# A change to a kernel

A Trainium2 kernel in raw Bass. Each change is traced through the code before it is run; then its result is given, and at the end why.

## The inputs

From the reference program:

~~~python
D_MODEL = 1024
BATCH = 1
SEQ = 256
DEPTH = 2
DEC_BATCH = 8
DEC_SEQ = 1
PAST_LEN = 2048
PAGE_SIZE = 128
N_AB_LAYERS = (DEPTH + 1) // 2
N_C_LAYERS = DEPTH // 2
CHUNK = 64
GLA_HEADS = 4
GLA_DK = D_MODEL // 2 // GLA_HEADS
GLA_DV = D_MODEL // GLA_HEADS
GLA_KEY = GLA_HEADS * GLA_DK
GLA_VAL = GLA_HEADS * GLA_DV
GLA_RANK = 16
GLA_NORMALIZER = 16.0
SSD_INNER = D_MODEL
SSD_HEADDIM = 64
SSD_HEADS = SSD_INNER // SSD_HEADDIM
SSD_STATE = 128
SSD_GROUPS = 2
SSD_CONV = 4
SSD_CONV_DIM = SSD_INNER + 2 * SSD_GROUPS * SSD_STATE
HG_EXPAND = 128
HG_HEADS = D_MODEL // HG_EXPAND
HG_F = HG_HEADS * HG_EXPAND
HG_I = D_MODEL
HG_DI = HG_I // HG_HEADS
N_EXPERTS = 16
N_GROUPS = 4
EXPERTS_PER_GROUP = N_EXPERTS // N_GROUPS
TOP_K = 2
D_FF_EXPERT = 512
ALPHA = (2 * DEPTH) ** 0.25
BETA = (8 * DEPTH) ** -0.25
EPS = 1e-5
AB_SPLITS = (GLA_KEY, GLA_KEY, GLA_VAL, GLA_VAL, GLA_RANK, SSD_INNER, SSD_CONV_DIM, SSD_HEADS)
AB_IN = sum(AB_SPLITS)
C_IN = sum(C_SPLITS)
~~~

The reference program's inputs, by name, type and shape:

~~~text
x_prompt: float32 [1, 256, 1024]
x_sample: float32 [8, 1, 1024]
state_gla: float32 [1, 8, 4, 128, 256]
state_ssd: float32 [1, 8, 16, 128, 64]
state_conv: float32 [1, 8, 3, 1536]
state_hgrn: float32 [1, 8, 8, 128, 128]
w_in_ab: float32 [1, 1024, 5664]
w_gk2: float32 [1, 16, 512]
b_gk2: float32 [1, 512]
gla_norm_w: float32 [1, 256]
conv_w: float32 [1, 4, 1536]
conv_b: float32 [1, 1536]
dt_bias: float32 [1, 16]
a_log: float32 [1, 16]
d_skip: float32 [1, 16]
ssd_norm_w: float32 [1, 1024]
w_out_ab: float32 [1, 2048, 1024]
w_in_c: float32 [1, 1024, 4096]
lower_bounds: float32 [2, 1024]
hg_norm_w: float32 [1, 128]
w_out_c: float32 [1, 1024, 1024]
router_w: float32 [1024, 16]
router_bias: float32 [16]
w_gate: float32 [2, 16, 1024, 512]
w_up: float32 [2, 16, 1024, 512]
w_down: float32 [2, 16, 512, 1024]
ln1_w: float32 [2, 1024]
ln1_b: float32 [2, 1024]
ln2_w: float32 [2, 1024]
ln2_b: float32 [2, 1024]
~~~

## The kernel

This version passes the check below. Parts that the changes do not touch are left out, as marked.

~~~python
from contextlib import ExitStack
import concourse.bass as bass
from concourse import mybir
F32 = mybir.dt.float32
ALU = mybir.AluOpType
ACT = mybir.ActivationFunctionType
AX = mybir.AxisListType.X
P = 128
D = 1024
DC = D // P
NP = 256
NB = 8
T = NP + NB
# ... lines 14 to 16 left out
C = 64
# ... lines 18 to 23 left out
HEAD_SCALE = 128 ** -0.5
# ... lines 25 to 28 left out
DR = 64
NORM_GLA, NORM_SSD, NORM_HG = 256, 512, 128
BIG = 1.0e30
V_BGK, V_GLAN, V_SSDN, V_LN1W, V_LN1B, V_LN2W, V_LN2B, V_HGN, V_LB = 0, 4, 6, 14, 30, 46, 62, 78, 79
V_N = 95
Q0, K0, VV0, G0, Z0, XS0, B0, C0 = 0, 4, 8, 16, 24, 32, 40, 42
AB_CHUNKS = 44
def trunk_program(nc, ins, outs):
# ... lines 37 to 40 left out
    with ExitStack() as ctx:
# ... lines 42 to 44 left out
        def sem(name):
            if name not in sems:
                sems[name] = ctx.enter_context(nc.semaphore(name))
            return sems[name]
        bank = [ctx.enter_context(nc.psum_tensor(f"bank{i}", [P, 512], F32)) for i in range(8)]
        ring = sb("ring", [P, SLOTS, SLOT_W])
        xT = sb("xT", [P, DC, T])
        A = sb("A", [P, AB_CHUNKS, T])
        W = sb("W", [P, 10880])
        ident = sb("ident", [P, P])
# ... lines 55 to 57 left out
        cols = sb("cols", [P, V_N])
        router = sb("router", [P, DC, E_N])
        rbias = sb("rbias", [P, E_N])
        small = sb("small", [16, 4])
        dskip = sb("dskip", [P, 8])
        lbc = sb("lbc", [P, 3, 8])
# ... lines 64 to 70 left out
        def area(base, *shape):
            n = 1
            for s in shape:
                n *= s
            assert base + n <= W.shape[1]
            v = W[:, base:base + n]
            if len(shape) == 2:
                v = v.rearrange("p (a b) -> p a b", a=shape[0])
            if len(shape) == 3:
                v = v.rearrange("p (a b c) -> p a b c", a=shape[0], b=shape[1])
            return v
# ... lines 82 to 85 left out
        def states(n, heads):
            return ring[:, n % SLOTS, :].rearrange("p (b h v) -> p b h v", b=HALF, h=heads)
        def state_fills(n0, heads, src):
            return [(states(n0 + i, heads).rearrange("p b h v -> p (b h) v"),
# ... lines 90 to 96 stand in the diff
        fills += state_fills(SSD_ST0, 16, state_ssd)
        for g in range(4):
            fills.append((chunks(len(fills), 16), w_out_ab[0, :, g * 256:g * 256 + 256].rearrange("(c p) n -> p c n", p=P)))
        MOE_SLOTS = 3 * E_N
        C_IN0 = MOE0 + MOE_SLOTS
        HG_ST0 = C_IN0 + 8
        C_OUT0 = HG_ST0 + 2
        MOE1 = C_OUT0 + 2
        slot = chunks
# ... lines 106 to 117 left out
        class Steps:
            def __init__(self, eng, name):
                self.eng, self.sem, self.n = eng, sem(name), 0
            def add(self, ins):
                ins.then_inc(self.sem, 1)
                self.n += 1
            def settle(self):
                self.eng.wait_ge(self.sem, self.n)
            def run(self, ins):
                self.add(ins)
                self.settle()
        def stage_end(eng, k):
            eng.sem_inc(sem("stage_ended"), 1)
            eng.wait_ge(sem("stage_ended"), 4 * k)
        def gathered(eng, copy, i, g):
            eng.wait_ge(sem("gather_ready"), 2 * g + (i + 1))
# ... lines 134 to 139 stand in the diff
            def last_reader(n):
                if n < GLA_ST0:
                    return "in0_ready", 4 * (n + 1)
# ... lines 143 to 148 left out
                if n < C_IN0:
# ... lines 150 to 156 left out
            def fill(n, dst, src):
                if n >= SLOTS:
                    name, value = last_reader(n - SLOTS)
                    sp.wait_ge(sem(name), value)
                sp.dma_start(dst, src).then_inc(sem(f"slot_filled{n % SLOTS}"), 16)
            def fill_experts(n0, layer):
                for i, (src, k) in enumerate(pair_views(layer, 0)):
                    fill(n0 + i, slot(n0 + i, k), src)
                with sp.Fori(1, PAIRS) as pair:
                    for i, (src, k) in enumerate(pair_views(layer, pair)):
                        sp.wait_ge(sem(MOE_READ[i // 2]), PAIRS * layer + pair)
                        sp.dma_start(slot(n0 + i, k), src).then_inc(sem(f"slot_filled{(n0 + i) % SLOTS}"), 16)
            def fill_over(layer):
                sp.wait_ge(sem("over_known"), layer + 1)
                flag = sp.value_load(over[0:1, 0:1], min_val=0, max_val=1)
                with sp.If(flag > 0):
                    for name in MOE_READ:
                        sp.wait_ge(sem(name), PAIRS * (layer + 1))
                    with sp.Fori(0, E_N) as e:
                        sp.wait_ge(sem("over_read"), E_N * layer + e + 1)
                        for i, (src, k) in enumerate(expert_views(layer, bass.ds(e, 1))):
                            sp.dma_start(slot(i, k), src).then_inc(sem(f"over_filled{i}"), 16)
                    sp.wait_ge(sem("over_read"), E_N * (layer + 1) + 1)
                if layer == 0:
# ... lines 181 to 204 stand in the diff
        wgk = area(9676, 512)[0:16, :]
        lrT = area(10188, T)[0:16, :]
        gkg = sb("gkg", [P, 4, T])
# ... lines 208 to 211 left out
        xtm = area(0, 2, D)
# ... lines 213 to 226 left out
        def head_area(h):
            b = 3072 * (h % 2)
            names = {}
            for i, n in enumerate(["G", "E1", "E2", "EL", "EG", "QD"]):
                names[n] = area(b + 256 * i, NP)
            names["ktm"] = area(b + 1536, NC, P)
            names["vtm"] = area(b + 2048, NC, 256)
            names["vdec"] = area(b + 1536, 256)[DR:DR + NB, :]
            names["kmask"] = area(b + 2048, NB, P)[DR:DR + NB, :, :]
            return names
# ... lines 237 to 240 left out
        def decode_state(layer, h, b):
            n0, heads = (HG_ST0, 8) if layer else (GLA_ST0, 4)
# ... lines 243 to 245 left out
        def slot_ready(eng, n):
            eng.wait_ge(sem(f"slot_filled{n % SLOTS}"), 16 * (n // SLOTS + 1))
# ... lines 248 to 264 left out
        dtT = sb("dtT", [16, 3, T])
        @block.gpsimd
        def _(pool):
# ... lines 268 to 286 left out
            pool.sem_inc(sem("consts_made"), 1)
            def gated_states(layer, nh, dv, dst_p, gates, wcol, between):
                H0, J = 4 * layer, dv // P
# ... lines 290 to 293 left out
                for h in range(nh):
# ... lines 295 to 297 left out
                    pool.dma_start(dst_p[0, 0, h], ST[:, h % 2, NC - 1, 0:dv]).then_inc(
# ... lines 299 to 305 left out
                for i in range(2):
                    pool.wait_ge(sem(f"heads_prompt_state_stored{i}"), 16 * (H0 + nh) // 2)
# ... lines 308 to 317 left out
            def store_states(n0, heads, dst, name):
                for i in range(2):
                    pool.dma_start(dst[0, HALF * i:HALF * (i + 1)].rearrange("b h k v -> k (b h) v"),
                                   states(n0 + i, heads).rearrange("p b h v -> p (b h) v")).then_inc(sem(name), 16)
            pool.wait_ge(sem("convout_ready"), 3)
            pool.dma_start(conv_p[0, 0], convout[5:8, :]).then_inc(sem("conv_stored"), 16)
            pool.dma_start(conv_s[0, :, 2], convout[8:16, :]).then_inc(sem("conv_stored"), 16)
# ... lines 325 to 338 left out
            def expert_start(layer):
                for j in range(2):
                    st.add(pool.tensor_copy(xg[:, j, :, PCAP:CAP], xT[:, :, NP:T]))
                st.settle()
                pool.sem_inc(sem("decode_inputs"), 1)
                st.run(pool.tensor_scalar(xacc[:, :, :], xT[:, :, :], ALPHA, None, ALU.mult))
                pool.sem_inc(sem("moe_residual"), 1)
            stage_end(pool, 3)
# ... lines 347 to 353 stand in the diff
            stage_end(pool, 6)
            stage_end(pool, 7)
            expert_start(1)
            stage_end(pool, 8)
# ... lines 358 to 360 left out
        def _(pe):
            pe.sem_inc(sem("over_read"), 1)
            pe.wait_ge(sem("consts_made"), 1)
            pe.wait_ge(sem("x_loaded"), 32)
            for c in range(DC):
# ... lines 366 to 407 stand in the diff
                per = 512 // dv
                F = NB // per
                F0 = 16 * layer
                def turn(h):
                    hb, n = head_area(h), H0 + h
# ... lines 413 to 420 left out
                    for j, rows in enumerate([ka(h)] + [va(h, j) for j in range(J)]):
                        tr = pe.matmul(bank[2][DR:DR + NB, j * P:(j + 1) * P], rows[:, NP:T], ident[:, :], start=True,
                                       stop=True)
                    tr.then_inc(sem("heads_v_turned"), 1)
# ... lines 425 to 431 left out
                    for c in range(NC):
                        s = slice(c * C, (c + 1) * C)
                        tr = pe.transpose(bank[3][0:C, c * P:(c + 1) * P], hb["EL"][:, s], ident[:, :])
                    tr.then_inc(sem("heads_k_turned"), 1)
                def update(h):
                    hb = head_area(h)
                    pe.wait_ge(sem("heads_kv_copied"), 3 * (H0 + h) + 3)
# ... lines 439 to 442 left out
                def decode(h, half):
                    hb, n = head_area(h), H0 + h
# ... lines 445 to 453 left out
                def outputs(h):
                    hb, n = head_area(h), H0 + h
# ... lines 456 to 494 left out
            def decays_token_major():
                pe.wait_ge(sem("dt_ready"), 1)
# ... lines 497 to 591 left out
            def out_project(n0, groups, kc, srcs, tag):
                m = 0
                per = DC // groups
                for g in range(groups):
                    slot_ready(pe, n0 + g)
                    w = slot(n0 + g, kc)
                    for i in range(per):
# ... lines 599 to 601 left out
                        mm.then_inc(sem(tag + "_ready"), 1)
# ... lines 603 to 612 left out
            def experts(n0, layer):
# ... lines 614 to 619 left out
                for b in range(2):
                    for c in range(DC):
                        tr = pe.transpose(bank[4 + 2 * b + c // 4][:, (c % 4) * P:(c % 4 + 1) * P],
                                          xT[:, c, b * P:(b + 1) * P], ident[:, :])
                        if c % 4 == 3:
                            tr.then_inc(sem("xtm_turned"), 1)
# ... lines 626 to 644 left out
                for q in range(8):
# ... lines 646 to 650 left out
                    pe.transpose(bank[4 + q % 4][:, NP:T], WS2[0:NB, 2 * q:2 * q + 2, :].rearrange("p e s -> p (e s)"),
                                 ident[0:NB, 0:NB]).then_inc(sem("pt_turned"), 1)
                pe.wait_ge(sem("pt_copied"), 8 * (layer + 1))
                pe.wait_ge(sem("decode_inputs"), layer + 1)
                with pe.Fori(0, PAIRS) as pair:
# ... lines 656 to 670 left out
                    for f in range(4):
                        tr = pe.transpose(bank[0][:, f * P:(f + 1) * P], hid[:, f * P:(f + 1) * P], ident[:, :])
                    tr.then_inc(sem("moe_turned"), 1)
# ... lines 674 to 697 left out
                with pe.If(flag > 0):
                    pe.wait_ge(sem("over_gates"), layer + 1)
                    for b in range(2):
                        tr = pe.transpose(bank[7][0:16, b * P:(b + 1) * P], rt[:, 6, b, :], ident[:, :])
                    tr.then_inc(sem("over_turned"), 1)
# ... lines 703 to 730 left out
            def out_chunks(c):
                return A[:, (VV0 + c) if c < 8 else (XS0 + c - 8), :]
            out_project(AB_OUT0, 4, 16, out_chunks, "out0")
            norm_sums(0, xT)
            stage_end(pe, 4)
# ... lines 736 to 756 stand in the diff
            out_project(C_OUT0, 2, 8, lambda c: A[:, 16 + c, :], "out1")
            norm_sums(2, xT)
            stage_end(pe, 7)
            experts(MOE1, 1)
            norm_sums(3, xacc)
            stage_end(pe, 8)
            for b, n in enumerate((P, P, NB)):
                for c in range(DC):
                    tr = pe.transpose(bank[2 * b + c // 4][0:n, (c % 4) * P:(c % 4 + 1) * P], xT[:, c, b * P:b * P + n],
                                      ident[:, :])
                    if c % 4 == 3:
                        tr.then_inc(sem("y_turned"), 1)
        @block.scalar
# ... lines 770 to 777 stand in the diff
            rows(V_GLAN, 2, gla_norm_w.rearrange("o (r p) -> (o r) p", p=P))
            rows(V_SSDN, 8, ssd_norm_w.rearrange("o (r p) -> (o r) p", p=P))
            for r, v in ((V_LN1W, ln1_w), (V_LN1B, ln1_b), (V_LN2W, ln2_w), (V_LN2B, ln2_b)):
                rows(r, 16, v.rearrange("o (r p) -> (o r) p", p=P))
            rows(V_HGN, 1, hg_norm_w)
            rows(V_LB, 16, lower_bounds.rearrange("o (r p) -> (o r) p", p=P))
            load(crows[0:24, :], state_conv[0].rearrange("b j n -> (b j) n"), "vectors_loaded")
            load(crows[24:28, :], conv_w[0], "vectors_loaded")
            load(crows[28:29, :], conv_b, "vectors_loaded")
            load(wgk[:, :], w_gk2[0], "vectors_loaded")
            load(router[:, :, :], router_w.rearrange("(c p) e -> p c e", p=P), "vectors_loaded")
            load(wsmall[:, :, 0:16], w_in_ab[0, :, 3072:3088].rearrange("(c p) n -> p c n", p=P), "vectors_loaded")
            load(wsmall[:, :, 16:32], w_in_ab[0, :, 5648:5664].rearrange("(c p) n -> p c n", p=P), "vectors_loaded")
            load(small[:, 0:1], dt_bias.rearrange("o h -> h o"), "vectors_loaded")
            load(small[:, 1:2], a_log.rearrange("o h -> h o"), "vectors_loaded")
            load(rbias[:, :], router_bias.rearrange("(o e) -> o e", o=1).to_broadcast([P, E_N]), "vectors_loaded")
            for i in range(2):
                load(dskip[64 * i:64 * i + 64, :],
                     d_skip.rearrange("o (j i) -> o i j", i=2)[:, i, :].to_broadcast([64, 8]), "vectors_loaded")
            st = Steps(act, "act_steps")
            for c in range(0, DC, 2):
# ... lines 799 to 847 stand in the diff
                    for i in range(NC // per):
                        act.copy(hb["vtm"][0:C, per * i:per * (i + 1), 0:dv],
                                 bank[i][0:C, :].rearrange("p (c v) -> p c v", v=dv)).then_inc(sem("heads_kv_copied"), 1)
                    if per == NC:
                        act.sem_inc(sem("heads_kv_copied"), 1)
                    act.wait_ge(sem("heads_k_turned"), (H0 + h) + 1)
                    act.copy(hb["ktm"][0:C, :, :], bank[3][0:C, :].rearrange("p (c k) -> p c k", k=P)).then_inc(
                        sem("heads_kv_copied"), 1)
                def squares(h):
                    act.wait_ge(sem("heads_out_copied"), (H0 + h) + 1)
                    o = A[:, (VV0 + 2 * h if layer == 0 else 16 + h):(VV0 + 2 * h if layer == 0 else 16 + h) + J, :]
# ... lines 859 to 866 stand in the diff
                between()
                for h in range(nh):
                    if h + 1 < nh:
# ... lines 870 to 876 stand in the diff
                act.sem_inc(sem("heads_roots"), 1)
            def copy_decays():
                act.wait_ge(sem("tm_ready"), 1)
                t = bank[7]
                st.add(act.copy(s_tm[:, :, :], t[:, 0:64].rearrange("p (a h) -> p a h", h=16)))
                st.add(act.copy(s_dd[0:NB, :], t[0:NB, 64:80]))
                st.add(act.copy(s_el[:, :, :], t[:, 80:112].rearrange("p (a h) -> p a h", h=16)))
# ... lines 884 to 892 stand in the diff
            act.wait_ge(sem("w_diff"), 1)
            st.add(act.activation(s_w[:, :, :], s_w[:, :, :], ACT.Exp))
            st.add(act.activation(s_el[:, :, :], s_el[:, :, :], ACT.Exp))
            st.settle()
            act.sem_inc(sem("w_exp"), 1)
            for g in range(2):
# ... lines 899 to 919 left out
                st.run(act.activation(s_sq[:, :, :], A[:, XS0 + 4 * g:XS0 + 4 * g + 4, :], ACT.Square,
                                      scale=NORM_SSD ** -0.5))
# ... lines 922 to 933 left out
            def experts(layer):
# ... lines 935 to 941 left out
                for i in range(4):
                    act.wait_ge(sem("xtm_turned"), 4 * layer + i + 1)
                    act.copy(xtm[:, i // 2, (i % 2) * 512:(i % 2 + 1) * 512], bank[4 + i][:, :]).then_inc(
                        sem("xtm_copied"), 1)
                gathered(act, act.copy, 0, GATHERS * layer)
                for q in range(8):
                    act.wait_ge(sem("pt_turned"), 8 * layer + q + 1)
                    act.copy(PT[:, q, :], bank[4 + q % 4][:, 0:T]).then_inc(sem("pt_copied"), 1)
                if layer == 0:
                    act.sem_inc(sem("y_copied0"), 1)
                with act.Fori(0, PAIRS) as pair:
                    p = pair + PAIRS * layer
                    act.wait_ge(sem("moe_gate"), p + 1)
                    act.activation(hid, bank[0][:, :], ACT.Silu).then_inc(sem("moe_silu"), 1)
                    gathered(act, act.copy, 0, pair + (GATHERS * layer + 1))
                    act.wait_ge(sem("moe_turned"), p + 1)
                    act.copy(hT, bank[0][:, :]).then_inc(sem("hT_copied"), 1)
                    act.wait_ge(sem("moe_down"), p + 1)
                    act.copy(Y[:, 0:512], bank[4][:, :]).then_inc(sem("y_copied0"), 1)
                act.wait_ge(sem("over_known"), layer + 1)
                flag = act.value_load(over[0:1, 0:1], min_val=0, max_val=1)
                with act.If(flag > 0):
                    with act.Fori(0, E_N) as e:
# ... lines 965 to 967 left out
                        act.copy(ogb, bank[6][:, 0:NP]).then_inc(sem("over_spread_copied"), 1)
                        for f in range(4):
                            act.wait_ge(sem("over_gu"), 4 * x + f + 1)
                            act.wait_ge(sem("over_hidden"), 4 * x + f + 1)
                            act.activation(og[:, f % 2, :], bank[f % 2][:, 0:NP], ACT.Silu).then_inc(sem("over_silu"), 1)
# ... lines 973 to 975 left out
                        act.sem_inc(sem("over_silu"), 4 * E_N)
            squares(0)
            stage_end(act, 4)
# ... lines 979 to 998 stand in the diff
            stage_end(act, 7)
            experts(1)
            squares(3)
            stage_end(act, 8)
            yrows = area(0, 3, D)
            for b, n in enumerate((P, P, NB)):
                for i in range(2):
                    act.wait_ge(sem("y_turned"), 2 * b + i + 1)
                    st.run(act.copy(yrows[0:n, b, i * 512:(i + 1) * 512], bank[2 * b + i][0:n, :]))
# ... lines 1008 to 1013 left out
        def _(dve):
            st = Steps(dve, "dve_steps")
            def tt(out, a, b, op):
                st.run(dve.tensor_tensor(out, a, b, op))
            for c in range(1, DC, 2):
# ... lines 1019 to 1062 stand in the diff
            st.run(dve.scalar_tensor_tensor(dtT[:, 0, :], dtT[:, 0, :], 0.0, dtT[:, 1, :], ALU.max, ALU.add))
            st.run(dve.tensor_scalar(dtT[:, 2, :], dtT[:, 0, :], small[:, 2:3], None, ALU.mult))
            for c in range(NCS):
                s = slice(c * CS, (c + 1) * CS)
                st.add(dve.tensor_tensor_scan(dtT[:, 1, s], ones[0:16, 0:CS], dtT[:, 2, s], 0.0, ALU.mult, ALU.add))
# ... lines 1068 to 1075 stand in the diff
                F0 = 16 * layer
                v4 = lambda t: t.rearrange("p (c t) -> p c t", t=C)
                def prep(h):
                    hb = head_area(h)
                    st.run(dve.tensor_tensor_scan(hb["G"], restart[:, :], ga(h)[:, 0:NP], 0.0, ALU.mult, ALU.add))
                    G4 = v4(hb["G"])
                    st.add(dve.tensor_tensor(v4(hb["E1"]), G4, G4[:, :, C // 2 - 1:C // 2].to_broadcast([P, NC, C]),
                                             ALU.subtract))
                    st.add(dve.tensor_tensor(v4(hb["EL"]), G4[:, :, C - 1:C].to_broadcast([P, NC, C]), G4, ALU.subtract))
                    st.settle()
                    dve.sem_inc(sem("heads_g_scanned"), 1)
                def prods(h):
                    hb = head_area(h)
                    dve.wait_ge(sem("heads_exps"), (H0 + h) + 1)
                    q, k = qa(h), ka(h)
                    st.add(dve.scalar_tensor_tensor(hb["E1"], q[:, 0:NP], scale, hb["E1"], ALU.mult, ALU.mult))
                    st.add(dve.tensor_tensor(hb["E2"], k[:, 0:NP], hb["E2"], ALU.mult))
                    st.add(dve.tensor_tensor(hb["EL"], k[:, 0:NP], hb["EL"], ALU.mult))
                    st.add(dve.scalar_tensor_tensor(hb["QD"], q[:, 0:NP], scale, hb["EG"], ALU.mult, ALU.mult))
                    st.settle()
                    dve.sem_inc(sem("heads_prepared"), 1)
                def decode_rows(h):
                    hb, n = head_area(h), H0 + h
# ... lines 1099 to 1106 left out
                def mask(h):
                    dve.wait_ge(sem("heads_scores_ready"), (H0 + h) + 1)
# ... lines 1109 to 1112 left out
                def states(h):
                    hb, n = head_area(h), H0 + h
# ... lines 1115 to 1136 left out
                def finish(h):
                    dve.wait_ge(sem("heads_out_ready"), (H0 + h) + 1)
                    o = oa(h)
                    st.add(dve.tensor_copy(o[:, :, 0:NP], bank[5][:, 0:J * NP].rearrange("p (j t) -> p j t", j=J)))
                    st.add(dve.tensor_copy(o[:, :, NP:T], bank[4][:, 256:256 + J * NB].rearrange("p (j b) -> p j b", j=J)))
                    st.settle()
                    dve.sem_inc(sem("heads_out_copied"), 1)
                def norm(h):
                    dve.wait_ge(sem("heads_square_sums"), (H0 + h) + 1)
# ... lines 1146 to 1153 stand in the diff
                for h in range(nh):
                    states(h)
                    decode(h, 0)
                    if h + 1 < nh:
                        prods(h + 1)
# ... lines 1159 to 1162 left out
                    if h + 2 < nh:
# ... lines 1164 to 1168 left out
                st.run(dve.reciprocal(gall, gall))
                for h in range(nh):
                    st.add(dve.tensor_tensor(oa(h), oa(h), ga(h).rearrange("p (o t) -> p o t", o=1).to_broadcast([P, J, T]),
# ... lines 1172 to 1178 stand in the diff
            dve.wait_ge(sem("w_exp"), 1)
            st.run(dve.tensor_tensor(s_w[:, :, :], s_w[:, :, :], s_tm[:, 2:4, :], ALU.mult))
            for g in range(2):
# ... lines 1182 to 1251 left out
            def add_out(tag):
                for m in range(DC):
                    dve.wait_ge(sem(tag + "_ready"), m + 1)
# ... lines 1255 to 1358 left out
            def experts(layer):
# ... lines 1360 to 1382 left out
                with dve.If(flag > 0):
# ... lines 1384 to 1386 left out
                    with dve.Fori(0, E_N) as e:
                        x = E0 + e
                        dve.tensor_copy(osel, ident[0:16, bass.ds(e, 1)].to_broadcast([16, P])).then_inc(sem("over_sel"), 1)
# ... lines 1390 to 1409 left out
            layer_norm(0, xT, V_LN1W, V_LN1B)
            stage_end(dve, 4)
            route(0)
# ... lines 1413 to 1432 stand in the diff
            stage_end(dve, 7)
            route(1)
            experts(1)
            layer_norm(3, xacc, V_LN2W + 8, V_LN2B + 8)
            stage_end(dve, 8)
_INS = ['x_prompt', 'x_sample', 'state_gla', 'state_ssd', 'state_conv', 'state_hgrn', 'w_in_ab', 'w_gk2', 'b_gk2',
        'gla_norm_w', 'conv_w', 'conv_b', 'dt_bias', 'a_log', 'd_skip', 'ssd_norm_w', 'w_out_ab', 'w_in_c',
# ... lines 1440 to 1443 left out
def kernel(**inputs):
# ... lines 1445 to 1449 left out
    for name in _INS:
        a = np.ascontiguousarray(inputs[name])
        arrays[f"in_{name}"] = a
        ins.append(nc.dram_tensor(f"in_{name}", a.shape, mybir.dt.from_np(a.dtype), kind="ExternalInput").ap())
    for i, shape in enumerate(_OUTS):
        outs.append(nc.dram_tensor(f"out_{i}", shape, F32, kind="ExternalOutput").ap())
# ... lines 1456 to 1458 left out
~~~

## The check

Each version is built for the chip and then run in the instruction-level simulator with its race detector on. The run must end, and the outputs must be finite and agree with the reference within bounds. A version can fail by a data race, a semaphore race, a deadlock, NaN or inf, wrong values, a read of memory that it has not written, or a refusal by the build. The simulator fills memory that was never written with NaN and refuses most reads of bytes that still belong to an earlier tile.

## Change 1, to the kernel above

~~~diff
--- before.py
+++ after.py
@@ -90,7 +90,12 @@
                      src[0, HALF * i:HALF * (i + 1)].rearrange("b h k v -> k (b h) v")) for i in range(2)]
         AB_IN0, GLA_ST0, SSD_ST0, AB_OUT0, MOE0 = 0, 11, 13, 15, 19
         fills = []
-        ab_cols = [g * 512 for g in range(6)] + [3088 + g * 512 for g in range(5)]
+        ab_cols = [4112, 4624, 5136, 3088, 3600, 0, 512, 1024, 1536, 2048, 2560]
+        ab_order = [c for first, n in ((XS0, 12), (Z0, 8), (Q0, 4), (K0, 4), (VV0, 8), (G0, 8))
+                    for c in range(first, first + n)]
+        c_groups = [2, 3, 0, 1, 4, 5, 6, 7]
+        c_order = [4 * g + i for g in c_groups for i in range(4)]
+        conv_place = [G0 + i for i in range(8)] + [VV0 + 4 + i for i in range(4)]
         for c0 in ab_cols:
             fills.append((chunks(len(fills), 8), w_in_ab[0, :, c0:c0 + 512].rearrange("(c p) n -> p c n", p=P)))
         fills += state_fills(GLA_ST0, 4, state_gla)
@@ -134,6 +139,11 @@
             copy(xg.rearrange("p j c s -> p c j s")[:, 4 * i:4 * i + 4, :, 0:PCAP],
                  bank[2 + i][:, 0:8 * PCAP].rearrange("p (c j s) -> p c j s", c=4, j=2)).then_inc(
                 sem(f"xg_copied{i}"), 1)
+        xrows = area(0, 3, D)
+        vrows = area(3072, P)
+        crows = area(3200, 12 * P)
+        wsmall = area(4736, 8, 32)
+        convout = area(4992, 12 * P)
         MOE_READ = ("moe_gate", "moe_up", "moe_down")
         @block.sync
         def _(sp):
@@ -181,24 +191,20 @@
                     with sp.If(flag < 1):
                         for i in range(3):
                             sp.sem_inc(sem(f"over_filled{i}"), 16 * E_N)
+            sp.dma_start(xrows[:, 0:2, :], x_prompt[0].rearrange("(b p) d -> p b d", p=P)).then_inc(sem("x_loaded"), 16)
+            sp.dma_start(xrows[0:NB, 2, :], x_sample.rearrange("b o d -> (b o) d")).then_inc(sem("x_loaded"), 16)
             for n, (dst, src) in enumerate(fills):
                 fill(n, dst, src)
             fill_experts(MOE0, 0)
             fill_over(0)
-            for g in range(8):
-                fill(C_IN0 + g, slot(C_IN0 + g, 8), w_in_c[0, :, g * 512:g * 512 + 512].rearrange("(c p) n -> p c n", p=P))
+            for i, g in enumerate(c_groups):
+                fill(C_IN0 + i, slot(C_IN0 + i, 8), w_in_c[0, :, g * 512:g * 512 + 512].rearrange("(c p) n -> p c n", p=P))
             for i, (dst, src) in enumerate(state_fills(HG_ST0, 8, state_hgrn)):
                 fill(HG_ST0 + i, dst, src)
             for g in range(2):
                 fill(C_OUT0 + g, slot(C_OUT0 + g, 8), w_out_c[0, :, g * 512:g * 512 + 512].rearrange("(c p) n -> p c n", p=P))
             fill_experts(MOE1, 1)
             fill_over(1)
-        xrows = area(0, 3, D)
-        vrows = area(3072, P)
-        crows = area(3200, 12 * P)
-        wsmall = area(4736, 8, 32)
-        convout = area(4992, 12 * P)
-        cacc = area(6528, 2, T)
         convc = area(7056, 12, 29)
         gka = area(7564, 4, T)
         gkz = area(8620, 4, T)
@@ -347,7 +353,7 @@
             stage_end(pool, 4)
             expert_start(0)
             stage_end(pool, 5)
-            pool.wait_ge(sem("hg_prepared"), 1)
+            pool.wait_ge(sem("in1_copied"), 32)
             gated_states(1, 8, 128, hg_p, lambda h, j: A[:, 24 + h, :], V_HGN, lambda h: None)
             pool.wait_ge(sem("heads_out_ready"), 12)
             store_states(HG_ST0, 8, hg_s, "hg_stored")
@@ -366,42 +372,50 @@
                 for b, n in enumerate((P, P, NB)):
                     tr = pe.transpose(bank[c][:, b * P:b * P + n], xrows[0:n, b, c * P:(c + 1) * P], ident[0:n, 0:n])
                 tr.then_inc(sem("xT_turned"), 1)
-            pe.wait_ge(sem("vectors_loaded"), 16 * 21)
             pe.wait_ge(sem("xT_copied"), 8)
-            pe.transpose(bank[0][:, 0:V_N], vrows[0:V_N, :], ident[0:V_N, 0:V_N]).then_inc(sem("vectors_turned"), 1)
-            for m in range(12):
-                tr = pe.transpose(bank[1][:, m * 29:(m + 1) * 29], crows[0:29, m * P:(m + 1) * P], ident[0:29, 0:29])
-            tr.then_inc(sem("vectors_turned"), 1)
-            pe.wait_ge(sem("xT_copied"), 8)
-            pe.wait_ge(sem("vectors_copied"), 2)
-            m = 0
-            for g in range(11):
-                slot_ready(pe, AB_IN0 + g)
-                w = slot(AB_IN0 + g, 8)
-                for i in range(4):
-                    if m >= 4:
-                        pe.wait_ge(sem(f"in0_copied{m % 2}"), (m - 4) // 2 + 1)
+            def turn_vectors():
+                pe.wait_ge(sem("vectors_loaded"), 16 * 21)
+                pe.transpose(bank[4][:, 0:V_N], vrows[0:V_N, :], ident[0:V_N, 0:V_N])
+                for m in range(12):
+                    tr = pe.transpose(bank[4][:, V_N + m * 29:V_N + (m + 1) * 29], crows[0:29, m * P:(m + 1) * P],
+                                      ident[0:29, 0:29])
+                tr.then_inc(sem("vectors_turned"), 1)
+            def turn_conv_rows(i):
+                pe.transpose(bank[5 + i // 4][0:16, (i % 4) * P:(i % 4 + 1) * P], A[:, XS0 + i, NP - 8:T],
+                             ident[:, :]).then_inc(sem("conv_turned"), 1)
+            def project_small():
+                pe.wait_ge(sem("vectors_copied"), 1)
+                pe.wait_ge(sem("convout_ready"), 3)
+                for i in range(2):
                     for c in range(DC):
-                        mm = pe.matmul(bank[m % 4][:, 0:T], w[:, c, i * P:(i + 1) * P], xT[:, c, :],
+                        mm = pe.matmul(bank[4 + i][0:16, 0:T], wsmall[:, c, 16 * i:16 * i + 16], xT[:, c, :],
                                        start=(c == 0), stop=(c == DC - 1))
-                    mm.then_inc(sem("in0_ready"), 1)
-                    m += 1
-            for i in range(2):
-                for c in range(DC):
-                    mm = pe.matmul(bank[4 + i][0:16, 0:T], wsmall[:, c, 16 * i:16 * i + 16], xT[:, c, :],
-                                   start=(c == 0), stop=(c == DC - 1))
-                mm.then_inc(sem("small_ready"), 1)
-            pe.wait_ge(sem("in0_copied0"), 22)
-            pe.wait_ge(sem("in0_copied1"), 22)
-            pe.wait_ge(sem("small_copied"), 2)
-            for m in range(12):
-                tr = pe.transpose(bank[5 + m // 4][0:16, (m % 4) * P:(m % 4 + 1) * P], A[:, XS0 + m, NP - 8:T],
-                                  ident[:, :])
-                if m % 4 == 3:
-                    tr.then_inc(sem("conv_turned"), 1)
-            for h in range(4):
-                mm = pe.matmul(bank[h][:, 0:T], wgk[:, h * P:(h + 1) * P], lrT[:, :], start=True, stop=True)
-                mm.then_inc(sem("gk_ready"), 1)
+                    mm.then_inc(sem("small_ready"), 1)
+            def project_gates():
+                pe.wait_ge(sem("small_copied"), 2)
+                for h in range(4):
+                    pe.matmul(bank[4 + h][:, 0:T], wgk[:, h * P:(h + 1) * P], lrT[:, :], start=True, stop=True
+                              ).then_inc(sem("gk_ready"), 1)
+            def project(n0, groups, name, extra):
+                m = 0
+                for g in range(groups):
+                    slot_ready(pe, n0 + g)
+                    w = slot(n0 + g, 8)
+                    for i in range(4):
+                        if m >= 4:
+                            pe.wait_ge(sem(name + "_copied"), m - 3)
+                        for job in extra.get(m, []):
+                            job()
+                        for c in range(DC):
+                            mm = pe.matmul(bank[m % 4][:, 0:T], w[:, c, i * P:(i + 1) * P], xT[:, c, :],
+                                           start=(c == 0), stop=(c == DC - 1))
+                        mm.then_inc(sem(name + "_ready"), 1)
+                        m += 1
+            extra = {m: [lambda i=m - 4: turn_conv_rows(i)] for m in range(4, 16)}
+            extra[8].append(turn_vectors)
+            extra[26] = [project_small]
+            extra[29] = [project_gates]
+            project(AB_IN0, 11, "in0", extra)
             stage_end(pe, 1)
             def gated_heads(layer, nh, dv, qa, ka, va, between):
                 H0, J = 4 * layer, dv // P
@@ -736,21 +750,8 @@
             experts(MOE0, 0)
             norm_sums(1, xacc)
             stage_end(pe, 5)
-            m = 0
-            for g in range(8):
-                slot_ready(pe, C_IN0 + g)
-                w = slot(C_IN0 + g, 8)
-                for i in range(4):
-                    if m >= 4:
-                        pe.wait_ge(sem(f"in1_copied{m % 2}"), (m - 4) // 2 + 1)
-                    for c in range(DC):
-                        mm = pe.matmul(bank[m % 4][:, 0:T], w[:, c, i * P:(i + 1) * P], xT[:, c, :],
-                                       start=(c == 0), stop=(c == DC - 1))
-                    mm.then_inc(sem("in1_ready"), 1)
-                    m += 1
-            pe.wait_ge(sem("hg_prepared"), 1)
-            pe.wait_ge(sem("in1_copied0"), 16)
-            pe.wait_ge(sem("in1_copied1"), 16)
+            project(C_IN0, 8, "in1", {})
+            pe.wait_ge(sem("in1_copied"), 32)
             gated_heads(1, 8, 128, lambda h: A[:, h, :], lambda h: A[:, 32 + h, :], lambda h, j: A[:, 16 + h, :],
                         lambda: None)
             stage_end(pe, 6)
@@ -770,8 +771,6 @@
         def _(act):
             def load(dst, src, name):
                 act.dma_start(dst, src, allow_slow_non_contiguous=True).then_inc(sem(name), 16)
-            load(xrows[:, 0:2, :], x_prompt[0].rearrange("(b p) d -> p b d", p=P), "x_loaded")
-            load(xrows[0:NB, 2, :], x_sample.rearrange("b o d -> (b o) d"), "x_loaded")
             def rows(r, n, v):
                 load(vrows[r:r + n, :], v, "vectors_loaded")
             rows(V_BGK, 4, b_gk2.rearrange("o (r p) -> (o r) p", p=P))
@@ -799,49 +798,51 @@
                 act.wait_ge(sem("xT_turned"), c + 1)
                 st.run(act.copy(xT[:, c, :], bank[c][:, 0:T]))
                 act.sem_inc(sem("xT_copied"), 1)
-            act.wait_ge(sem("vectors_turned"), 1)
-            st.run(act.copy(cols[:, :], bank[0][:, 0:V_N]))
-            act.sem_inc(sem("vectors_copied"), 1)
-            st.run(act.activation(small[:, 2:3], small[:, 1:2], ACT.Exp))
-            act.wait_ge(sem("lb_diff"), 1)
-            st.run(act.activation(lbc[:, 0, :], lbc[:, 2, :], ACT.Tanh, scale=0.5))
-            act.sem_inc(sem("lb_tanh"), 1)
-            for m in range(0, AB_CHUNKS, 2):
-                act.wait_ge(sem("in0_ready"), m + 1)
-                act.copy(A[:, m, :], bank[m % 4][:, 0:T]).then_inc(sem("in0_copied0"), 1)
-            act.wait_ge(sem("in0_copied0"), 22)
-            act.wait_ge(sem("in0_copied1"), 22)
-            act.wait_ge(sem("conv_turned"), 3)
-            for a0 in (G0, Z0):
-                st.run(act.activation(A[:, a0:a0 + 8, :], A[:, a0:a0 + 8, :], ACT.Silu))
-            for m in range(12):
-                act.wait_ge(sem("conv_done"), m + 1)
-                act.activation(A[:, XS0 + m, :], cacc[:, m % 2, :], ACT.Silu).then_inc(sem("conv_silu"), 1)
-            act.wait_ge(sem("conv_silu"), 12)
-            for h in range(4):
-                act.wait_ge(sem("gk_ready"), h + 1)
-                st.run(act.activation(gkz[:, h, :], bank[h][:, 0:T], ACT.Identity, bias=cols[:, V_BGK + h:V_BGK + h + 1]))
-            st.run(act.activation(gka[:, :, :], gkz[:, :, :], ACT.Abs))
-            st.run(act.activation(gka[:, :, :], gka[:, :, :], ACT.Exp, scale=-1.0))
-            st.run(act.activation(gka[:, :, :], gka[:, :, :], ACT.Ln, bias=1.0))
-            act.wait_ge(sem("small_copied"), 2)
-            st.run(act.activation(dtT[:, 0, :], dtT[:, 0, :], ACT.Identity, bias=small[:, 0:1]))
-            st.run(act.activation(dtT[:, 1, :], dtT[:, 0, :], ACT.Abs))
-            st.run(act.activation(dtT[:, 1, :], dtT[:, 1, :], ACT.Exp, scale=-1.0))
-            st.run(act.activation(dtT[:, 1, :], dtT[:, 1, :], ACT.Ln, bias=1.0))
-            act.sem_inc(sem("gates_ln"), 1)
+            def exps(layer, h):
+                hb, n = head_area(h), 4 * layer + h
+                act.wait_ge(sem("heads_g_scanned"), n + 1)
+                st.add(act.activation(hb["E2"], hb["E1"], ACT.Exp, scale=-1.0))
+                st.add(act.activation(hb["EG"], hb["G"], ACT.Exp))
+                st.add(act.activation(hb["EL"], hb["EL"], ACT.Exp))
+                st.settle()
+                act.activation(hb["E1"], hb["E1"], ACT.Exp).then_inc(sem("heads_exps"), 1)
+                act.wait_ge(sem("heads_exps"), n + 1)
+            def small_exp():
+                act.wait_ge(sem("vectors_copied"), 1)
+                act.activation(small[:, 2:3], small[:, 1:2], ACT.Exp).then_inc(sem("a_exp"), 1)
+            def bound_tanh():
+                act.wait_ge(sem("lb_diff"), 1)
+                act.activation(lbc[:, 0, :], lbc[:, 2, :], ACT.Tanh, scale=0.5).then_inc(sem("lb_tanh"), 1)
+            def conv_silu(i):
+                act.wait_ge(sem("conv_done"), i + 1)
+                act.wait_ge(sem("conv_turned"), i + 1)
+                act.activation(A[:, XS0 + i, :], A[:, conv_place[i], :], ACT.Silu).then_inc(sem("conv_silu"), 1)
+            def gate_logs():
+                act.wait_ge(sem("gkz_ready"), 1)
+                for out, z in ((gka[:, :, :], gkz[:, :, :]), (dtT[:, 1, :], dtT[:, 0, :])):
+                    st.run(act.activation(out, z, ACT.Abs))
+                    st.run(act.activation(out, out, ACT.Exp, scale=-1.0))
+                    st.run(act.activation(out, out, ACT.Ln, bias=1.0))
+                act.sem_inc(sem("gates_ln"), 1)
+            def dt_exp():
+                act.wait_ge(sem("dt_scanned"), 1)
+                act.activation(dtT[:, 2, :], dtT[:, 1, :], ACT.Exp).then_inc(sem("dt_ready"), 1)
+            def take(order, name, kinds, extra):
+                for m, c in enumerate(order):
+                    act.wait_ge(sem(name + "_ready"), m + 1)
+                    func, scale = kinds(c)
+                    act.activation(A[:, c, :], bank[m % 4][:, 0:T], func, scale=scale).then_inc(sem(name + "_copied"), 1)
+                    for job in extra.get(m, []):
+                        job()
+            extra = {m: [lambda i=m - 12: conv_silu(i)] for m in range(12, 24)}
+            extra[10] = [small_exp]
+            extra[13].append(bound_tanh)
+            extra[33] = [gate_logs]
+            extra[37] = [dt_exp, lambda: exps(0, 0)]
+            take(ab_order, "in0", lambda c: (ACT.Silu if G0 <= c < XS0 else ACT.Copy, 1.0), extra)
             def gated_heads(layer, nh, dv, between):
                 H0, J = 4 * layer, dv // P
                 per = 512 // dv
-                def exps(h):
-                    hb = head_area(h)
-                    act.wait_ge(sem("heads_g_scanned"), (H0 + h) + 1)
-                    st.add(act.activation(hb["E2"], hb["E1"], ACT.Exp, scale=-1.0))
-                    st.add(act.activation(hb["EG"], hb["G"], ACT.Exp))
-                    st.add(act.activation(hb["EL"], hb["EL"], ACT.Exp))
-                    st.settle()
-                    act.activation(hb["E1"], hb["E1"], ACT.Exp).then_inc(sem("heads_exps"), 1)
-                    act.wait_ge(sem("heads_exps"), (H0 + h) + 1)
                 def copy_rows(h):
                     hb = head_area(h)
                     act.wait_ge(sem("heads_v_turned"), (H0 + h) + 1)
@@ -859,8 +860,7 @@
                     st.add(act.activation(SQ[:, 0:J, :], o, ACT.Square, scale=dv ** -0.5))
                     st.settle()
                     act.sem_inc(sem("heads_squared"), 1)
-                exps(0)
-                exps(1)
+                exps(layer, 1)
                 st.run(act.activation(decx[:, 0:nh, :], (gkg[:, 0:4, NP:T] if layer == 0 else A[:, 8:16, NP:T]), ACT.Exp))
                 act.sem_inc(sem("dec_exps"), 1)
                 copy_rows(0)
@@ -870,7 +870,7 @@
                         copy_rows(h + 1)
                     squares(h)
                     if h + 2 < nh:
-                        exps(h + 2)
+                        exps(layer, h + 2)
                 gall = gkg[:, :, :] if layer == 0 else A[:, 8:16, :]
                 act.wait_ge(sem("heads_normed"), H0 + nh)
                 st.run(act.activation(gall, gall, ACT.Sqrt))
@@ -884,9 +884,8 @@
                 st.add(act.copy(s_egd[:, :, :], t[:, 112:240].rearrange("p (a h) -> p a h", h=16)))
                 st.settle()
                 act.sem_inc(sem("tm_copied"), 1)
-            act.wait_ge(sem("dt_scanned"), 1)
-            st.run(act.activation(dtT[:, 2, :], dtT[:, 1, :], ACT.Exp))
-            act.sem_inc(sem("dt_ready"), 1)
+            act.wait_ge(sem("in0_copied"), AB_CHUNKS)
+            act.wait_ge(sem("conv_silu"), 12)
             stage_end(act, 1)
             gated_heads(0, 4, 256, copy_decays)
             stage_end(act, 2)
@@ -979,20 +978,13 @@
             experts(0)
             squares(1)
             stage_end(act, 5)
-            for m in range(0, 32, 2):
-                act.wait_ge(sem("in1_ready"), m + 1)
-                act.copy(A[:, m, :], bank[m % 4][:, 0:T]).then_inc(sem("in1_copied0"), 1)
-            act.wait_ge(sem("in1_copied0"), 16)
-            act.wait_ge(sem("in1_copied1"), 16)
-            st.add(act.activation(A[:, 8:16, :], A[:, 8:16, :], ACT.Tanh, scale=0.5))
-            st.settle()
-            act.sem_inc(sem("hg_tanh"), 1)
-            st.add(act.activation(A[:, 0:8, :], A[:, 0:8, :], ACT.Silu))
-            st.add(act.activation(A[:, 24:32, :], A[:, 24:32, :], ACT.Silu))
-            st.settle()
-            act.wait_ge(sem("hg_forget"), 1)
-            st.run(act.activation(A[:, 8:16, :], A[:, 8:16, :], ACT.Ln))
-            act.sem_inc(sem("hg_log"), 1)
+            def forget_logs():
+                act.wait_ge(sem("hg_forget"), 1)
+                act.activation(A[:, 8:16, :], A[:, 8:16, :], ACT.Ln).then_inc(sem("hg_log"), 1)
+            def c_kind(c):
+                group = c // 8
+                return (ACT.Silu, 1.0) if group in (0, 3) else (ACT.Tanh, 0.5) if group == 1 else (ACT.Copy, 1.0)
+            take(c_order, "in1", c_kind, {11: [forget_logs], 19: [lambda: exps(1, 0)]})
             gated_heads(1, 8, 128, lambda: None)
             stage_end(act, 6)
             squares(2)
@@ -1019,44 +1011,42 @@
                 dve.wait_ge(sem("xT_turned"), c + 1)
                 st.run(dve.tensor_copy(xT[:, c, :], bank[c][:, 0:T]))
                 dve.sem_inc(sem("xT_copied"), 1)
-            dve.wait_ge(sem("vectors_turned"), 2)
-            st.run(dve.tensor_copy(convc[:, :, :], bank[1][:, 0:348].rearrange("p (m r) -> p m r", r=29)))
+            dve.wait_ge(sem("vectors_turned"), 1)
+            st.add(dve.tensor_copy(cols[:, :], bank[4][:, 0:V_N]))
+            st.add(dve.tensor_copy(convc[:, :, :], bank[4][:, V_N:V_N + 348].rearrange("p (m r) -> p m r", r=29)))
+            st.settle()
             dve.sem_inc(sem("vectors_copied"), 1)
-            dve.wait_ge(sem("vectors_copied"), 2)
-            dve.wait_ge(sem("consts_made"), 1)
-            st.run(dve.tensor_tensor(lbc[:, 2, :], cols[:, V_LB + 8:V_LB + 16], cols[:, V_LB:V_LB + 8], ALU.subtract))
-            dve.sem_inc(sem("lb_diff"), 1)
-            dve.wait_ge(sem("lb_tanh"), 1)
-            st.run(dve.tensor_scalar(lbc[:, 1, :], lbc[:, 0, :], -0.25, 0.25, ALU.mult, ALU.add))
-            st.run(dve.tensor_scalar(small[:, 2:3], small[:, 2:3], -1.0, None, ALU.mult))
-            for m in range(1, AB_CHUNKS, 2):
-                dve.wait_ge(sem("in0_ready"), m + 1)
-                dve.tensor_copy(A[:, m, :], bank[m % 4][:, 0:T]).then_inc(sem("in0_copied1"), 1)
-            dve.wait_ge(sem("small_ready"), 2)
-            dve.tensor_copy(lrT[:, :], bank[4][0:16, 0:T]).then_inc(sem("small_copied"), 1)
-            dve.tensor_copy(dtT[:, 0, :], bank[5][0:16, 0:T]).then_inc(sem("small_copied"), 1)
-            dve.wait_ge(sem("in0_copied0"), 22)
-            dve.wait_ge(sem("in0_copied1"), 22)
-            for i in range(3):
-                dve.wait_ge(sem("conv_turned"), i + 1)
-                dve.tensor_copy(convout[0:16, i * 512:(i + 1) * 512], bank[5 + i][0:16, :]).then_inc(sem("convout_ready"), 1)
+            dve.tensor_tensor(lbc[:, 2, :], cols[:, V_LB + 8:V_LB + 16], cols[:, V_LB:V_LB + 8], ALU.subtract
+                              ).then_inc(sem("lb_diff"), 1)
             for m in range(12):
-                x, acc, cc = A[:, XS0 + m, :], cacc[:, m % 2, :], convc[:, m, :]
-                if m >= 2:
-                    dve.wait_ge(sem("conv_silu"), m - 1)
+                x, acc, cc = A[:, XS0 + m, :], A[:, conv_place[m], :], convc[:, m, :]
+                dve.wait_ge(sem("in0_copied"), m + 1)
                 st.run(dve.tensor_scalar(acc, x, cc[:, 27:28], cc[:, 28:29], ALU.mult, ALU.add))
                 for j in range(3):
                     sh = 3 - j
+                    old = cc[:, 0:24].rearrange("p (b j) -> p b j", j=3)[:, :, j]
                     st.add(dve.scalar_tensor_tensor(acc[:, sh:NP], x[:, 0:NP - sh], cc[:, 24 + j:25 + j],
                                                     acc[:, sh:NP], ALU.mult, ALU.add))
-                    old = cc[:, 0:24].rearrange("p (b j) -> p b j", j=3)[:, :, j]
-                    if j < 2:
-                        st.run(dve.scalar_tensor_tensor(acc[:, NP:T], old, cc[:, 24 + j:25 + j], acc[:, NP:T],
-                                                        ALU.mult, ALU.add))
-                    else:
-                        st.settle()
-                        dve.scalar_tensor_tensor(acc[:, NP:T], old, cc[:, 24 + j:25 + j], acc[:, NP:T],
-                                                 ALU.mult, ALU.add).then_inc(sem("conv_done"), 1)
+                    st.add(dve.scalar_tensor_tensor(acc[:, NP:T], old, cc[:, 24 + j:25 + j], acc[:, NP:T],
+                                                    ALU.mult, ALU.add))
+                    st.settle()
+                dve.sem_inc(sem("conv_done"), 1)
+            dve.wait_ge(sem("conv_turned"), 12)
+            for i in range(3):
+                dve.tensor_copy(convout[0:16, i * 512:(i + 1) * 512], bank[5 + i][0:16, :]).then_inc(sem("convout_ready"), 1)
+            dve.wait_ge(sem("lb_tanh"), 1)
+            st.run(dve.tensor_scalar(lbc[:, 1, :], lbc[:, 0, :], -0.25, 0.25, ALU.mult, ALU.add))
+            dve.wait_ge(sem("a_exp"), 1)
+            st.run(dve.tensor_scalar(small[:, 2:3], small[:, 2:3], -1.0, None, ALU.mult))
+            dve.wait_ge(sem("small_ready"), 2)
+            dve.tensor_copy(lrT[:, :], bank[4][0:16, 0:T]).then_inc(sem("small_copied"), 1)
+            dve.tensor_scalar(dtT[:, 0, :], bank[5][0:16, 0:T], small[:, 0:1], None, ALU.add).then_inc(sem("small_copied"), 1)
+            for h in range(4):
+                dve.wait_ge(sem("gk_ready"), h + 1)
+                st.add(dve.tensor_scalar(gkz[:, h, :], bank[4 + h][:, 0:T], cols[:, V_BGK + h:V_BGK + h + 1], None, ALU.add))
+            st.settle()
+            dve.wait_ge(sem("small_copied"), 2)
+            dve.sem_inc(sem("gkz_ready"), 1)
             dve.wait_ge(sem("gates_ln"), 1)
             st.run(dve.tensor_scalar(gkz[:, :, :], gkz[:, :, :], 0.0, 1.0 / 16.0, ALU.min, ALU.mult))
             st.run(dve.scalar_tensor_tensor(gkg[:, :, :], gka[:, :, :], -1.0 / 16.0, gkz[:, :, :], ALU.mult, ALU.add))
@@ -1068,8 +1058,7 @@
             st.add(dve.tensor_copy(dtT[:, 1, NP:T], dtT[:, 2, NP:T]))
             st.settle()
             dve.sem_inc(sem("dt_scanned"), 1)
-            stage_end(dve, 1)
-            def gated_heads(layer, nh, dv, qa, ka, ga, oa, scale):
+            def gated_heads(layer, nh, dv, qa, ka, ga, oa, scale, start):
                 H0, J = 4 * layer, dv // P
                 per = 512 // dv
                 F = NB // per
@@ -1146,8 +1135,9 @@
                     st.run(dve.tensor_scalar(ga(h), bank[2][:, 0:T], EPS, None, ALU.add))
                     dve.sem_inc(sem("heads_normed"), 1)
                 prep(0)
+                start()
+                prods(0)
                 prep(1)
-                prods(0)
                 decode_rows(0)
                 mask(0)
                 dve.wait_ge(sem("dec_exps"), layer + 1)
@@ -1172,7 +1162,7 @@
                                              ALU.mult))
                 st.settle()
             gated_heads(0, 4, 256, lambda h: A[:, Q0 + h, :], lambda h: A[:, K0 + h, :], lambda h: gkg[:, h, :],
-                        lambda h: A[:, VV0 + 2 * h:VV0 + 2 * h + 2, :], HEAD_SCALE)
+                        lambda h: A[:, VV0 + 2 * h:VV0 + 2 * h + 2, :], HEAD_SCALE, lambda: stage_end(dve, 1))
             stage_end(dve, 2)
             st.run(dve.tensor_tensor(s_w[:, :, :], s_el[:, :, :], s_tm[:, 0:2, :], ALU.subtract))
             dve.sem_inc(sem("w_diff"), 1)
@@ -1413,20 +1403,16 @@
             experts(0)
             layer_norm(1, xacc, V_LN2W, V_LN2B)
             stage_end(dve, 5)
-            for m in range(1, 32, 2):
-                dve.wait_ge(sem("in1_ready"), m + 1)
-                dve.tensor_copy(A[:, m, :], bank[m % 4][:, 0:T]).then_inc(sem("in1_copied1"), 1)
-            dve.wait_ge(sem("hg_tanh"), 1)
             for h in range(8):
+                dve.wait_ge(sem("in1_copied"), h + 1)
                 k = A[:, 32 + h, :]
                 st.run(dve.tensor_scalar(k, A[:, 8 + h, :], -1.0, 1.0, ALU.mult, ALU.add))
                 st.run(dve.tensor_scalar(k, k, lbc[:, 1, h:h + 1], None, ALU.mult))
-            st.run(dve.tensor_scalar(A[:, 8:16, :], A[:, 32:40, :], -1.0, 1.0, ALU.mult, ALU.add))
+                st.run(dve.tensor_scalar(A[:, 8 + h, :], k, -1.0, 1.0, ALU.mult, ALU.add))
             dve.sem_inc(sem("hg_forget"), 1)
             dve.wait_ge(sem("hg_log"), 1)
-            dve.sem_inc(sem("hg_prepared"), 1)
             gated_heads(1, 8, 128, lambda h: A[:, h, :], lambda h: A[:, 32 + h, :], lambda h: A[:, 8 + h, :],
-                        lambda h: A[:, 16 + h:17 + h, :], 1.0)
+                        lambda h: A[:, 16 + h:17 + h, :], 1.0, lambda: dve.wait_ge(sem("in1_copied"), 16))
             stage_end(dve, 6)
             add_out("out1")
             layer_norm(2, xT, V_LN1W + 8, V_LN1B + 8)
~~~

### Trace

1. Hunks in order.
- Setup: `ab_cols` is reordered; `ab_order`, `c_groups`, `c_order` and `conv_place` are added.
- `xrows`, `vrows`, `crows`, `wsmall` and `convout` move up; `cacc` goes.
- Sync engine: the two x loads come here from the scalar queue; the C weight groups follow `c_groups`.
- Pool: `hg_prepared` becomes `in1_copied` 32.
- PE: `project` with side jobs; vectors in bank 4, conv rows in banks 5-7, small and gate products in banks 4-7.
- PE layer 1: `project`, then `in1_copied` 32.
- ACT: it evacuates every projection chunk through `take`, with jobs; `exps` is lifted out.
- DVE: vector copies, the conv accumulator in `A[:, conv_place[m], :]`, biases added from PSUM, `stage_end(dve, 1)` moved into `start`, `prods(0)` before `prep(1)`.
- DVE layer 1: per-head forget work, without `hg_prepared`.

2. Do columns and chunks still agree? Groups 4112, 4624, 5136 give conv chunks 32..43; 3088, 3600 give Z 24..31; 0 gives Q 0..3; 512 gives K 4..7; 1024, 1536 give VV 8..15; 2048, 2560 give G 16..23. `ab_order` has counts 12, 8, 4, 4, 8, 8 = 44 in that order. For C, groups 2,3,0,1,4..7 give chunks 8..15, 0..7, 16..31. `c_kind` gives Tanh at 0.5 for 8..15, Silu for 0..7 and 24..31, Copy for 16..23, as the removed code did. `G0 <= c < XS0` is 16..31, the two old Silu ranges. The values agree.

3. Main banks. PE at m waits `in0_copied` >= m-3: m=4 needs 1, so bank 0 is read; m=20 needs 17, so copy 16 is done; m=43 needs 40, so copy 39 has left bank 3. Only ACT increments this semaphore. ACT and PE are never in the same bank.

4. Side banks. `xT_copied` 8 frees all eight. Conv turns at m=4..15 write banks 5, 6, 7, four each. Vectors at m=8 use bank 4, columns 0..443 of 512. The DVE reads bank 4 after `vectors_turned`, and banks 5-7 only after `conv_turned` 12. At m=26 `project_small` waits `vectors_copied` 1 and `convout_ready` 3 before writing banks 4 and 5. At m=29 `project_gates` waits `small_copied` 2; banks 6 and 7 were already released by `convout_ready`. The DVE reads bank 4+h after `gk_ready` h+1, while PE can only be in another bank. No two engines meet in a bank, which is the PSUM collision rule of the Trainium skill.

5. Conv chunks. PE turn i at m=4+i follows `in0_copied` i+1, so the chunk is written. The DVE waits the same count and accumulates in chunk 16+i, or 12..15 for i=8..11. Do prompt and decode updates clash? Columns sh:256 and 256:264 are disjoint, and `settle` separates the taps. ACT's `conv_silu(i)` waits `conv_done` and `conv_turned`, i+1 each, so both readers of chunk 32+i have finished before it is overwritten.

6. Can `take` overwrite an accumulator too early? Jobs run at m=12..23; chunk 12 is taken at m=32 and chunk 16 at m=36. At m=32 ACT needs `in0_ready` 33, which PE posts after `in0_copied` 29; ACT's copy 28 is queued behind conv_silu 11. The ScalarE queue is strict FIFO in the Trainium skill, so the read precedes the write.

7. Is there a cycle of waits? ACT at m=10 wants `vectors_copied`, which the DVE gives after PE m=8; PE there needs five copies. ACT at m=12 wants `conv_done` 1, which needs five copies, through PE m=8. `lb_diff` comes before the conv loop. PE at m=26 needs 23 copies, so jobs to conv_silu(10) and, for `convout_ready`, all DVE conv work, which needs 12 copies and PE m=15. Before `small_ready` the DVE waits `lb_tanh` (ACT m=13) and `a_exp` (m=10). ACT m=33 waits `gkz_ready`, fed by PE m=29, which needs 26 copies. ACT m=37 waits `dt_scanned` and `heads_g_scanned` 1; the DVE reaches both from `gates_ln`, since `prep(0)` precedes `start()`. Then all stage waits can meet 4. Every edge points back.

8. Is early `prep(0)` safe in W? It writes words 0..512 and 768..1024, inside `xrows`. The DVE has waited `xT_turned` 8, after PE's last read of `xrows`. `prep(1)` starts at 3072, over `vrows` and `crows`, but after `start()`; PE has ended stage 1 by then. `convout` from 4992 is stored by pool DMA; the `conv_stored` wait would be in left-out lines, and the stage order for its reuse is unchanged.

9. Who writes the moved inputs? The x DMAs add 32 to `x_loaded`, PE's wait. The vector loads count 9+3+1+1+2+2+1+2 = 21, matching 16 * 21. `small` and `wsmall` are covered by the same wait, passed on through `vectors_turned`. The dropped DVE `consts_made` wait: PE waits it before the transposes whose `xT_turned` the DVE waits, so the constants are ordered. `small[:, 0:1]` is [16,1] beside PSUM rows 0:16, one tensor input, legal for the DVE; no narrow PSUM write is added.

10. `dtT`: ACT's `gate_logs` reads row 0 after `gkz_ready`, which follows `small_copied` 2. `dt_exp` overwrites row 2 only after the DVE settled its reads and posted `dt_scanned`. `gkz` is rewritten after `gates_ln`, posted after settled reads.

11. Layer 1. The DVE waits `in1_copied` h+1 for chunk 8+h, then settles k and forget and posts `hg_forget`. ACT at m=11 takes Ln of 8..15 and posts `hg_log`; the DVE scans afterwards. `exps(1, 0)` at m=19 waits `heads_g_scanned` 5; layer 0 gave 4, `prep(0)` the fifth. `start` waits 16, so q chunks 0..7 are present for `prods`. Beside its ring slots PE's projection needs only copies, so no cycle appears.

12. Without `hg_prepared`, does PE read k at `A[:, 32 + h, :]` unordered? `in1_copied` 32 comes from ACT after it waited `hg_forget` at m=11, which follows every settled k write. Pool's gate chunks 24..31 are covered by 32 itself. ACT's later Exp of `A[:, 8:16, NP:T]` follows its own Ln: the ACT wait at m=19 depends on the DVE's `hg_log` wait. `prods(0)` needs only `exps(1, 0)`, so moving `prep(1)` behind it blocks nothing.

13. Ring: `in0_ready` 4*(n+1) still marks slot n's last read, as `project` posts four per group. C readers are in left-out lines; counts per slot stay four. Whether left-out lines use `cacc` or a removed semaphore cannot be seen.

14. Weighing: no fault was found. The riskiest new access is PE's read of k in layer 1, closed by `act.wait_ge(sem("hg_forget"), 1)` ahead of the last copies; next is accumulator reuse in `A`, closed by FIFO order and `in0_copied`. The forecast is a pass, with residual doubt over a detector stricter about same-engine reuse.

Verdict before the run: it passes the check (chance of passing: 79 in 100).

### Result

The version passed the check.

## Why change 1 passed

A near version failed with a data race:

~~~text
PsumBankConflict: PSUM bank conflict (core 0): PE WRITE(bank0) and the earlier Activation READ(bank0) both use PSUM bank 0, partitions 0-31, and nothing orders them: the earlier instruction is Activation instruction #91 and engine PE is only synchronized with Activation instructions through #90.
Prior Instruction I-3611 : ACT Activation wait:S[in0_ready]>=41 out=[dt.float32@A_set+5280:[[11616, 128], [1, 264]]] in=[dt.float32@bank0_set:[[512, 128], [1, 264]], 0, 1, 0] func=ActivationFunctionType.Silu  update:S[in0_copied]++1
[cut]
~~~

From that version to this one:

~~~diff
--- before.py
+++ after.py
@@ -885,4 +885,6 @@
                 st.settle()
                 act.sem_inc(sem("tm_copied"), 1)
+            act.wait_ge(sem("in0_copied"), AB_CHUNKS)
+            act.wait_ge(sem("conv_silu"), 12)
             stage_end(act, 1)
             gated_heads(0, 4, 256, copy_decays)
~~~

It could most easily have broken at the end of the input projection. `project` makes PE wait `in0_copied` only to m-3, so its last trip, m=43, proves copies 0 to 39. Copies 40 to 43 out of banks 0 to 3 have no PE wait. After `stage_end(pe, 1)` PE reuses the banks for the heads.

The line that holds is `act.wait_ge(sem("in0_copied"), AB_CHUNKS)` before `stage_end(act, 1)`. Only ACT's copies raise that semaphore, so 44 means every copy has completed. `act.wait_ge(sem("conv_silu"), 12)` does the same for the convolution results.

The near version differs only by those two lines. Its message names the ACT read with `wait:S[in0_ready]>=41`, which is m=40, bank 0, chunk 20, against a PE write of bank 0, with PE synchronized only through the instruction before.

The deciding rule is on the Trainium skill's PSUM page: the sequencer waits for earlier instructions to be dispatched, not completed, so the `sem_inc` in `stage_end` is no completion signal. The message agrees. That page also makes a collision on one bank and quadrant a real hardware error; the near version on a chip was not run.

The trace in hindsight. No step decided it: step 3's "ACT and PE are never in the same bank" stops at m=43, where PE has proof of copies up to 39 only. The last four are held by the added `in0_copied` 44 wait, which no step quotes; step 7's "all stage waits can meet 4" tests progress, not completion, and step 14 ranks other accesses as riskiest.

Step 7 is false at "PE at m=26 needs 23 copies, so jobs to conv_silu(10)": copy 22 is issued before its own job, so the jobs needed run to conv_silu(9). No cycle follows either way.

Steps 8 and 13 rest partly on left-out lines. The pass settles the doubt about same-engine reuse in the simulator.

To carry over. When PSUM evacuation moves to one engine and the producer's waits trail by four banks, check that the last four copies are waited for by completion before a bare `sem_inc` announces the end of the stage.
